# A change to a kernel

A Trainium2 kernel in raw Bass. Each change is traced through the code before it is run; then its result is given, and at the end why.

## The inputs

From the reference program:

~~~python
D_MODEL = 1024
BATCH = 1
SEQ = 2048
DEPTH = 1
A_HEADS = 4
A_DK = 128
A_DV = 128
A_QK = A_HEADS * A_DK
A_WIDTH = A_HEADS * A_DV
CHUNK = 64
B_HEADS = 8
B_KV_HEADS = 2
B_HEAD_DIM = 64
B_GROUP = B_HEADS // B_KV_HEADS
B_WIDTH = B_HEADS * B_HEAD_DIM
B_KV = B_KV_HEADS * B_HEAD_DIM
WINDOW = 128
BLOCK = 128
MIX_WIDTH = A_WIDTH + B_WIDTH
D_FF = -(-8 * D_MODEL // (3 * 256)) * 256
EPS = 1e-6
IN_SIZES = (A_QK, A_QK, A_WIDTH, A_WIDTH, B_WIDTH, B_KV, B_KV)
IN_COLS = sum(IN_SIZES)
SPLITS = tuple(int(s) for s in np.cumsum(IN_SIZES)[:-1])
kernel_name = 'hymba_hgrn2_swa_sink_alibi_block'
_drawn_inputs = setup_inputs
def setup_inputs(seed: int = 0) -> dict:
    key = jax.random.key(seed)
    ks = jax.random.split(key, 13)
    f32 = jnp.float32
    nrm = lambda k, shape, scale: jax.random.normal(k, shape, f32) * scale
    return {
        'x': jax.random.normal(ks[0], (BATCH, SEQ, D_MODEL), f32),
        'ln1_g': 1.0 + nrm(ks[1], (DEPTH, D_MODEL), 0.02),
        'w_in': nrm(ks[2], (DEPTH, D_MODEL, IN_COLS), D_MODEL ** -0.5),
        'lb_logits': nrm(ks[3], (DEPTH + 1, A_QK), 0.1),
        'hgrn_norm_g': 1.0 + nrm(ks[4], (DEPTH, A_WIDTH), 0.02),
        'attn_sinks': nrm(ks[5], (DEPTH, B_HEADS), 0.5),
        'attn_norm_g': 1.0 + nrm(ks[6], (DEPTH, B_WIDTH), 0.02),
        'w_out': nrm(ks[7], (DEPTH, MIX_WIDTH, D_MODEL), MIX_WIDTH ** -0.5),
        'ln2_g': 1.0 + nrm(ks[8], (DEPTH, D_MODEL), 0.02),
        'w_gate': nrm(ks[9], (DEPTH, D_MODEL, D_FF), D_MODEL ** -0.5),
        'w_up': nrm(ks[10], (DEPTH, D_MODEL, D_FF), D_MODEL ** -0.5),
        'w_down': nrm(ks[11], (DEPTH, D_FF, D_MODEL), D_FF ** -0.5),
        'final_g': 1.0 + nrm(ks[12], (D_MODEL,), 0.02),
    }
def setup_inputs(seed=0):
    import zlib
    import numpy as np
    out = dict(_drawn_inputs(seed))
    spreads = {}
    factors = {'lb_logits': 8.0,
     'hgrn_norm_g': 8.0,
     'attn_sinks': 3.336,
     'attn_norm_g': 4.602,
     'ln2_g': 4.975,
     'final_g': 2.888}
    for name, (base, spread) in spreads.items():
        noise = np.random.default_rng([zlib.crc32(name.encode()), seed]).standard_normal(out[name].shape)
        drawn = base * np.exp(spread * noise) if base else spread * noise
        out[name] = __import__('jax').numpy.asarray(drawn.astype(out[name].dtype))
    for name, factor in factors.items():
        out[name] = (out[name] * factor).astype(out[name].dtype)
    return out
~~~

## The kernel

This version passes the check below. Parts that the changes do not touch are left out, as marked.

~~~python
import math
from contextlib import ExitStack
import concourse.bass as bass
from concourse import mybir
F32 = mybir.dt.float32
F32R = mybir.dt.float32r
I32 = mybir.dt.int32
ALU = mybir.AluOpType
ACT = mybir.ActivationFunctionType
AX_X = mybir.AxisListType.X
P = 128
T = 512
TB = T // P
# ... lines 14 to 17 left out
PAIRS = 4
BLOCK = 128
EPS = 1e-6
MASKED = -1e30
STEPS = PAIRS * TB
# ... lines 23 to 35 left out
SCORE, PROBS, P_TURN, PV = 2, 3, 4, 5
# ... lines 37 to 66 left out
    if slot in Q_SLOT:
# ... lines 68 to 77 left out
def step_at(slot, first):
    return slot - first if 0 <= slot - first < STEPS else None
def block_program(nc, x, ln1_g, w_in, lb_logits, hgrn_norm_g, attn_sinks, attn_norm_g, w_out, ln2_g,
                  w_gate, w_up, w_down, final_g, out):
    S, D = x.shape[1], x.shape[2]
# ... lines 83 to 112 left out
    with ExitStack() as ctx:
        def sem(name):
            return ctx.enter_context(nc.semaphore(name))
        def sems(name, n):
            return [sem(f"{name}{i}") for i in range(n)]
        K = 1024
        LOWER, MIDDLE, TOP = 16512, 128 * K, 229344
        ctx.enter_context(nc.sbuf_tensor("memory", [P, (TOP - LOWER) // 4], F32))
        def at(name, shape, offset, dt=F32):
            return nc.alloc_sbuf_tensor_at(name, list(shape), dt, offset=offset)
# ... lines 123 to 137 left out
        dist_at = small_at + 2 * K
        os_at = dist_at + 5 * K
# ... lines 140 to 147 left out
        raw = [at(f"raw{i}", (P, 8, P), raw_at + 4 * K * i) for i in range(2)]
        whi = [at(f"whi{i}", (P, 8, P), whi_at + 4 * K * i, F32R) for i in range(2)]
        wlo = [at(f"wlo{i}", (P, 8, P), wlo_at + 4 * K * i, F32R) for i in range(2)]
        kk = at("kk", (P, 2, KV, T + BLOCK), kk_at, F32R)
        kst = at("kst", (P, TB, P), kst_at)
# ... lines 153 to 160 stand in the diff
        xs = [at(f"xs{i}", (P, D), xs_at + 4 * K * i) for i in range(2)]
        h_main = [at(f"h{b}", (P, D), h_at + 4 * K * b) for b in range(TB)]
        h_last = [at(f"h_last{b}", (P, D), kk_at + 4 * K * b) for b in range(TB)]
        small = [small_at]
        def sb(name, shape):
            place = small[0]
            small[0] += (4 * math.prod(shape[1:]) + 31) // 32 * 32
            assert small[0] <= dist_at
# ... lines 169 to 171 left out
        ga = sb("ga", [P, HEADS]); gb = sb("gb", [P, PAIRS])
# ... lines 173 to 181 left out
        mx = sb("mx", [P, 2]); nm = sb("nm", [P, 2, 2]); nms = sb("nms", [P, 2])
        es = sb("es", [P, 2]); rs = sb("rs", [P, 2, 2]); den = sb("den", [P, 2]); rd = sb("rd", [P, 2])
# ... lines 184 to 192 left out
        oT = [tile(f"oT{i}", 8 + i) for i in range(PAIRS)]
        pr = [tile(f"pr{i}", 12 + i) for i in range(2)]
        pr_dump = tile("pr_dump", 12, (P, D))
        pT = [tile(f"pT{i}", 14 + i) for i in range(2)]
# ... lines 197 to 254 left out
        def wait_u_stored(eng, it, j=7):
# ... lines 256 to 258 left out
        X = [ctx.enter_context(nc.psum_tensor(f"X{i}", [P, T], F32)) for i in range(4)]
        BANKS = ((M[0], M[1], M[2]), (M[3], X[0], X[1]))
        def banks_of(p, g):
            return BANKS[(p + g) % 2]
        def down_banks(p, q):
            return BANKS[(p + q) % 2] + (X[2 + (p + q) % 2],)
        def prep_banks(it, b):
            return ((X[0:2], X[2:4]) if it == 0 else (M[0:2], M[2:4]))[b % 2]
        s_par = sem("s_par")
        s_idn = sem("s_idn")
        s_ini = sem("s_ini")
        s_ini2 = sem("s_ini2")
        s_ini3 = sem("s_ini3")
        s_dst = sem("s_dst")
# ... lines 273 to 300 left out
        s_qhi = sem("s_qhi")
        s_bvT = sem("s_bvT")
        s_vtr = sem("s_vtr")
        s_vals = sem("s_vals")
        s_q = sem("s_q")
# ... lines 306 to 316 stand in the diff
        s_pv = sem("s_pv")
        s_oT = sem("s_oT")
        s_osq = sem("s_osq")
        s_oacc = sem("s_oacc")
        s_ssum = sem("s_ssum")
        s_sroot = sem("s_sroot")
        s_srr = sem("s_srr")
        s_smul = sem("s_smul")
# ... lines 325 to 331 stand in the diff
        s_tg = sem("s_tg")
        s_f = sem("s_f")
        s_cum = sem("s_cum")
        s_inv = sem("s_inv")
        s_key0 = sem("s_key0")
# ... lines 337 to 386 left out
        s_res = sem("s_res")
        s_css = sem("s_css")
        s_csum = sem("s_csum")
        s_croot = sem("s_croot")
        s_crr = sem("s_crr")
# ... lines 392 to 398 stand in the diff
            if slot == K_SLOT:
                eng.wait_ge(s_k, it * 4 + 4)
            elif slot == V_SLOT:
                eng.wait_ge(s_bvT, it + 1)
            elif slot in Q_SLOT:
                eng.wait_ge(s_q, it * 2 * PAIRS + 2 * Q_SLOT.index(slot) + 2)
# ... lines 405 to 433 left out
        def _(sp):
            def load(it, n, src, dst=None):
# ... lines 436 to 438 left out
                sp.dma_start(raw[s][:, :, :] if dst is None else dst, src).then_inc(s_raw[s], 16)
# ... lines 440 to 480 left out
            def load_operand(p, o, part=None):
# ... lines 482 to 489 left out
                if p == 0 and o == T3:
                    sp.wait_ge(s_score, NSB * STEPS)
                if p == 0 and o == T1:
                    sp.wait_ge(s_ptr, NSB * STEPS)
                    sp.wait_ge(s_pv, NSB * STEPS)
# ... lines 495 to 714 left out
        def _(pe):
# ... lines 716 to 758 left out
            def first_group(slot, half):
                tokens = slice(half * 2 * P, (half + 1) * 2 * P)
# ... lines 761 to 767 left out
            def out_a(it, k, first, last_k):
# ... lines 769 to 773 left out
                else:
                    pe.wait_ge(s_yblo, it * PAIRS + k - HEADS + 1)
                pe.wait_ge(s_lo[unit % 2], it * UH + unit // 2 + 1)
                for c in (1, 2, 0, 3):
                    if first and c < 3:
                        wait_group_read(pe, it, {1: 19, 2: 20, 0: 21}[c])
                    if first and c == 3:
                        pe.wait_ge(s_oT, it * PAIRS + PAIRS)
                    last = out_product(M[c][:, :], unit % 2, k, kk, c, first, last_k)
                return last
            def v_values(it):
                pe.wait_ge(s_bvT, it + 1)
                pe.wait_ge(s_h, it * KD)
                for b in range(TB):
                    last = tr(X[1][:, b * P:(b + 1) * P], ivT[:, b * P:(b + 1) * P], ident[:, :])
                last.then_inc(s_vtr, 1)
            def scores(it, i):
# ... lines 791 to 794 left out
                if b == 0:
                    pe.wait_ge(s_q, it * 2 * PAIRS + 2 * p + 2)
                if i:
                    pe.wait_ge(s_bias, it * STEPS + i)
                for par in range(2):
                    for part in range(2):
                        last = mm(X[0][:, par * 2 * BLOCK:(par + 1) * 2 * BLOCK],
                                  qs[p % 2][par][:, b * P:(b + 1) * P],
                                  kk[:, part, p // 2, b * P:b * P + 2 * BLOCK], start=(part == 0), stop=(part == 1))
                last.then_inc(s_score, 1)
            def p_turn(it, i):
# ... lines 806 to 827 stand in the diff
                pe.wait_ge(s_iv, it * HEADS + a + 1)
                if a:
                    pe.wait_ge(s_ya, it * HEADS + a)
                elif it:
                    pe.wait_ge(s_h, it * KD)
                for b in range(TB):
                    last = tr(X[3][:, b * P:(b + 1) * P], ivT[:, b * P:(b + 1) * P], ident[:, :])
                last.then_inc(s_ivtr, 1)
            def keys(it, a):
# ... lines 837 to 842 left out
                for b in range(TB):
                    last = mm(X[2][:, b * P:(b + 1) * P], key[:, b * P:(b + 1) * P],
                              qdec[a % 2][:, b * P:(b + 1) * P], start=True, stop=True)
                last.then_inc(s_a, 1)
            def key_turn(it, a):
                pe.wait_ge(s_kst, it * HEADS + a + 1)
                pe.wait_ge(s_ivt, it * HEADS + a + 1)
                for b in range(TB):
                    last = tr(X[3][:, b * P:(b + 1) * P], kstate[:, b * P:(b + 1) * P], ident[:, :])
                last.then_inc(s_ktr, 1)
            def update(it, a):
                pe.wait_ge(s_kz, it * HEADS + a + 1)
                pe.wait_ge(s_am, it * HEADS + a + 1)
                for b in range(TB):
                    for c in range(2):
                        rows = slice(CHUNK * c, CHUNK * c + CHUNK)
                        last = mm(X[2 + c][:, b * P:(b + 1) * P], kst[rows, b, :], iv[rows, b * P:(b + 1) * P],
                                  start=True, stop=True)
                last.then_inc(s_upd, 1)
            def output(it, a):
                pe.wait_ge(s_st, it * NCH * HEADS + NCH * a + NCH - 1)
                for b in range(TB):
                    mm(X[2][:, b * P:(b + 1) * P], amask[:, b, :], iv[:, b * P:(b + 1) * P],
                       start=(b == 0), stop=False, skip_group_check=True)
                for n in range(NCH):
                    before = state[:, a, :] if n == 0 else st[(n - 1) // 4][:, (n - 1) % 4, :]
                    b, c = divmod(n, 2)
                    last = mm(X[2][CHUNK * c:CHUNK * c + CHUNK, b * P:(b + 1) * P],
# ... lines 871 to 878 left out
            def u_turn(it, j):
# ... lines 880 to 887 left out
                else:
# ... lines 889 to 892 left out
                    else:
                        pe.wait_ge(s_bias, (it + 1) * STEPS + STEPS)
# ... lines 895 to 898 left out
            def slots(it):
                for slot in range(SLOTS):
# ... lines 901 to 916 left out
                    if slot == SWA_SUM:
                        pe.wait_ge(s_oacc, it * (PAIRS - 1) + PAIRS - 1)
# ... lines 919 to 1012 left out
            pe.wait_ge(s_ini, INI)
# ... lines 1014 to 1026 left out
        def _(act):
            A = nc.scalar.activation
            def make_hi(it, n):
                s, k = n % 2, it * UH + n // 2
                act.wait_ge(s_raw[s], k * 16 + 16)
                A(whi[s][:, :, :], raw[s][:, :, :], ACT.Copy).then_inc(s_hi[s], 1)
# ... lines 1033 to 1042 left out
            def x_hi(it, b):
                for half, bank in enumerate(prep_banks(it, b)):
                    act.wait_ge(s_ptr0, it * 2 * TB + 2 * b + half + 1)
                    A(uhi[:, 4 * half:4 * half + 4, b * P:(b + 1) * P],
                      bank[:, :].rearrange("p (c t) -> p c t", c=4), ACT.Copy).then_inc(s_xuhi, 1)
            def head_group(it, a, part, bank):
# ... lines 1049 to 1056 left out
                if part == 2:
                    if a:
                        act.wait_ge(s_ivtr, it * HEADS + a)
                    A(ivT[:, :], bank, ACT.Copy).then_inc(s_iv, 1)
# ... lines 1061 to 1064 left out
            def iv_turn(it, a):
# ... lines 1066 to 1068 left out
                A(iv[:, :], X[3][:, :], ACT.Copy).then_inc(s_ivt, 1)
            def key_turn(it, a):
# ... lines 1071 to 1073 left out
                A(kst[:, :, :], X[3][:, :].rearrange("p (b k) -> p b k", b=TB), ACT.Copy).then_inc(s_kz, 1)
            def output(it, a):
# ... lines 1076 to 1079 left out
                for b in range(TB):
                    tokens = slice(b * P, (b + 1) * P)
                    A(sqo[:, tokens], X[2][:, tokens], ACT.Square, accum_out=oss[:, b:b + 1]).then_inc(s_sq, 1)
# ... lines 1083 to 1088 left out
                    h_root(it - 1)
            def head_mul(it, a):
                act.wait_ge(s_ya, it * HEADS + a + 1)
                A(yhi[:, a, :], gate[a % 2][:, :], ACT.Copy).then_inc(s_yahi, 1)
            def scores(it, i):
# ... lines 1094 to 1102 stand in the diff
            def p_turn(it, i):
# ... lines 1104 to 1110 stand in the diff
                    act.wait_ge(s_oT, it * PAIRS + p + 1)
                    if p >= 2:
                        act.wait_ge(s_oacc, it * (PAIRS - 1) + p - 1)
                    elif it:
                        act.wait_ge(s_hss, it * TB)
                    A(sqs[min(p, 1)][:, :], oT[p][:, :], ACT.Square).then_inc(s_osq, 1)
            def swa_hi(it, p):
                act.wait_ge(s_yb, it * PAIRS + p + 1)
                A(yhi[:, HEADS + p, :], oT[p][:, :], ACT.Copy).then_inc(s_ybhi, 1)
            def u_out(it, j):
# ... lines 1121 to 1125 left out
                else:
                    act.wait_ge(s_score, (it + 1) * STEPS + STEPS)
                    act.wait_ge(s_u, (it + 1) * TB)
                A(u_tile(it, j)[:, :], X[0 if it < NSB - 1 else 2 + j % 2][:, :], ACT.Copy).then_inc(s_uev, 1)
# ... lines 1130 to 1154 left out
            def slots(it):
                for slot in range(SLOTS):
# ... lines 1157 to 1166 left out
                    if slot == V_SLOT:
                        A(ivT[:, :], bank, ACT.Copy).then_inc(s_bvT, 1)
                    if slot == BV_TURN:
                        act.wait_ge(s_vtr, it + 1)
                        act.wait_ge(s_vcar, it + 1)
                        A(vals[:, 1:TB + 1, :], X[1][:, :].rearrange("p (b k) -> p b k", b=TB),
                          ACT.Copy).then_inc(s_vals, 1)
                    if slot == K_SLOT:
                        act.wait_ge(s_kcar, it + 1)
                        for g in range(KV):
                            rows = slice(64 * g, 64 * g + 64)
                            for half in (rows, slice(64 - 64 * g, 128 - 64 * g)):
                                A(kk[half, 0, g, BLOCK:BLOCK + T], bank[rows, :], ACT.Copy).then_inc(s_khi, 1)
                    if slot in Q_SLOT:
                        p = Q_SLOT.index(slot)
                        if p >= 2:
                            act.wait_ge(s_score, it * STEPS + (p - 1) * TB)
                        elif it >= 2:
                            for par in range(2):
                                act.wait_ge(s_us[2 * p + par], 32 * (it - 1))
# ... lines 1187 to 1343 left out
            def row_hi(p, rr):
                act.wait_ge(s_ring[rr % CRING], 32 * row_loads(p, rr))
                hi, _, raw_r = RING[rr % CRING]
                A(hi[:, :, :], raw_r[:, :, :], ACT.Copy).then_inc(s_rowhi, 1)
# ... lines 1348 to 1393 left out
            act.wait_ge(s_ini, INI)
            act.wait_ge(s_ini2, 3)
# ... lines 1396 to 1406 left out
        def _(dve):
            V = nc.vector
            def parameters():
                dve.wait_ge(s_par, 5 * 16)
                V.tensor_tensor(f_mul[:, :], lbl[:, 0, :], lbl[:, 1, :], ALU.max).then_inc(s_ini2, 1)
                dve.wait_ge(s_ini2, 1)
                for l in range(2):
                    V.tensor_tensor(lbs[:, 2 + l, :], lbl[:, l, :], f_mul[:, :], ALU.subtract).then_inc(s_ini2, 1)
                dve.wait_ge(s_ini3, 2)
                V.tensor_tensor(f_add[:, :], lbs[:, 0, :], lbs[:, 1, :], ALU.add).then_inc(s_ini2, 1)
                dve.wait_ge(s_ini2, 4)
                V.reciprocal(f_mul[:, :], f_add[:, :]).then_inc(s_ini2, 1)
                dve.wait_ge(s_ini2, 5)
                V.tensor_tensor(lbs[:, 2, :], lbs[:, 0, :], f_mul[:, :], ALU.mult).then_inc(s_ini2, 1)
                dve.wait_ge(s_ini2, 6)
                V.tensor_scalar(f_mul[:, :], lbs[:, 2, :], -0.5, 0.5, ALU.mult, ALU.add).then_inc(s_ini2, 1)
# ... lines 1423 to 1430 stand in the diff
                V.tensor_tensor(wlo[s][:, :, :], raw[s][:, :, :], whi[s][:, :, :].bitcast(F32),
                                ALU.subtract).then_inc(s_lo[s], 1)
            def x_rn(it, b0, b1):
                n = roots_of(it, b0)
                dve.wait_ge(s_xroot, n)
                V.reciprocal(xrn[:, b0:b1], xnrm[:, b0:b1]).then_inc(s_xr, 1)
            def x_scale(it, b, x):
                dve.wait_ge(s_xr, roots_of(it, b))
                V.scalar_tensor_tensor(out=x[:, :], in0=x[:, :], scalar=xrn[:, b:b + 1], in1=g1row[:, :],
                                       op0=ALU.mult, op1=ALU.mult).then_inc(s_xn, 1)
            def x_lo(it, b):
                columns = slice(b * P, (b + 1) * P)
                for half, bank in enumerate(prep_banks(it, b)):
                    uh, ul = (u[:, 4 * half:4 * half + 4, columns] for u in (uhi, ulo))
                    dve.wait_ge(s_xuhi, it * 2 * TB + 2 * b + half + 1)
                    V.tensor_tensor(ul, bank[:, :].rearrange("p (c t) -> p c t", c=4), uh.bitcast(F32),
                                    ALU.subtract).then_inc(s_xulo, 1)
            def denominators(it, i):
# ... lines 1449 to 1482 stand in the diff
                if part == 0:
                    dve.wait_ge(s_tf, n + 1)
                    V.tensor_scalar(forget[:, :], forget[:, :], f_mul[:, a:a + 1], f_add[:, a:a + 1],
                                    ALU.mult, ALU.add).then_inc(s_f, 1)
# ... lines 1487 to 1489 left out
                    for c in range(NCH):
                        r = slice(c * CHUNK, (c + 1) * CHUNK)
                        last = V.tensor_tensor_scan(cum[w][:, r], forget[:, r], ones[:, 0:CHUNK], 1.0, ALU.mult, ALU.mult)
                    last.then_inc(s_cum, 1)
                if part == 1:
                    dve.wait_ge(s_tq, n + 1)
                    V.scalar_tensor_tensor(out=gateq[:, :], in0=gateq[:, :], scalar=1.0, in1=bank,
                                           op0=ALU.add, op1=ALU.mult).then_inc(s_qs, 1)
# ... lines 1498 to 1500 left out
                    V.scalar_tensor_tensor(out=qdec[w][:, :], in0=gateq[:, :], scalar=0.5, in1=cum[w][:, :],
                                           op0=ALU.mult, op1=ALU.mult).then_inc(s_qdec, 1)
                if part in (1, 2):
                    half = slice((part - 1) * (T // 2), part * (T // 2))
# ... lines 1505 to 1507 left out
                    V.reciprocal(cuminv[:, half], cum[w][:, half]).then_inc(s_inv, 1)
                if part == 3:
                    dve.wait_ge(s_tg, n + 1)
                    V.scalar_tensor_tensor(out=gate[w][:, :], in0=gate[w][:, :], scalar=1.0, in1=bank,
                                           op0=ALU.add, op1=ALU.mult).then_inc(s_gs, 1)
            def keys(it, a):
# ... lines 1514 to 1517 left out
                V.tensor_tensor(amask[:, :, :].bitcast(I32),
                                X[2][:, :].rearrange("p (b c) -> p b c", b=TB).bitcast(I32),
                                causal[:, :].bitcast(I32).rearrange("p (o c) -> p o c", o=1)
                                .broadcast_to([P, TB, P]), ALU.bitwise_and).then_inc(s_am, 1)
            def update(it, a):
# ... lines 1523 to 1529 left out
                for c in range(NCH):
# ... lines 1531 to 1534 left out
                    V.scalar_tensor_tensor(out=st[c // 4][:, c % 4, :], in0=before,
                                           scalar=cum[a % 2][:, last_token:last_token + 1],
                                           in1=X[2 + c % 2][:, (c // 2) * P:(c // 2 + 1) * P],
                                           op0=ALU.mult, op1=ALU.add).then_inc(s_st, 1)
            def head_sum(it, a):
# ... lines 1540 to 1543 left out
                V.reciprocal(hrnrm[:, :], hnrm[:, :]).then_inc(s_arr, 1)
                dve.wait_ge(s_arr, n + 1)
                V.tensor_tensor(sqo[:, :].rearrange("p (b v) -> p b v", b=TB),
                                X[2][:, :].rearrange("p (b v) -> p b v", b=TB),
                                hrnrm[:, :].rearrange("p (b o) -> p b o", o=1).broadcast_to([P, TB, P]),
                                ALU.mult).then_inc(s_y1, 1)
                if it and a == 0:
                    h_rroot(it - 1)
            def head_mul(it, a):
# ... lines 1553 to 1555 left out
                V.scalar_tensor_tensor(out=gate[a % 2][:, :], in0=X[3][:, :], scalar=ga[:, a:a + 1],
                                       in1=gate[a % 2][:, :], op0=ALU.mult, op1=ALU.mult).then_inc(s_ya, 1)
            def head_lo(it, a):
                dve.wait_ge(s_yahi, it * HEADS + a + 1)
                V.tensor_tensor(ylo[:, a, :], gate[a % 2][:, :], yhi[:, a, :].bitcast(F32),
                                ALU.subtract).then_inc(s_yalo, 1)
            def swa_mul(it, p):
                dve.wait_ge(s_osq, it * PAIRS + p + 1)
                V.scalar_tensor_tensor(out=oT[p][:, :], in0=oT[p][:, :], scalar=gb[:, p:p + 1],
                                       in1=X[1][:, :], op0=ALU.mult, op1=ALU.mult).then_inc(s_yb, 1)
            def swa_lo(it, p):
                dve.wait_ge(s_ybhi, it * PAIRS + p + 1)
                V.tensor_tensor(ylo[:, HEADS + p, :], oT[p][:, :], yhi[:, HEADS + p, :].bitcast(F32),
                                ALU.subtract).then_inc(s_yblo, 1)
            def slots(it):
                for slot in range(SLOTS):
                    i = step_at(slot, PROBS)
                    if i is not None:
                        denominators(it, i)
                    mul = head_at(slot, NORM_MUL)
                    if mul is not None:
                        head_mul(it, mul)
                    n = unit_made_at(slot)
                    if n is not None:
# ... lines 1580 to 1582 left out
                    if slot == K_SLOT:
                        dve.wait_ge(s_khi, it * 4 + 4)
                        for g in range(KV):
                            rows = slice(64 * g, 64 * g + 64)
                            for half in (rows, slice(64 - 64 * g, 128 - 64 * g)):
                                V.tensor_tensor(kk[half, 1, g, BLOCK:BLOCK + T], bank[rows, :],
                                                kk[rows, 0, g, BLOCK:BLOCK + T].bitcast(F32),
                                                ALU.subtract).then_inc(s_k, 1)
                    if slot in Q_SLOT:
                        p = Q_SLOT.index(slot)
                        dve.wait_ge(s_qhi, it * PAIRS + p + 1)
                        for par in range(2):
                            rows, others = slice(64 * par, 64 * par + 64), slice(64 - 64 * par, 128 - 64 * par)
                            V.tensor_tensor(qs[p % 2][par][others, :], bank[rows, :],
                                            qs[p % 2][par][rows, :].bitcast(F32), ALU.subtract).then_inc(s_q, 1)
# ... lines 1598 to 1603 stand in the diff
                    if mul is not None:
                        head_lo(it, mul)
                    if slot == SWA_SUM:
                        dve.wait_ge(s_sroot, it + 1)
                        V.reciprocal(srnrm[:, :], snrm[:, :]).then_inc(s_srr, 1)
# ... lines 1609 to 1611 left out
                    i = step_at(slot, PV)
                    if i is not None and i % TB == TB - 1:
                        dve.wait_ge(s_pv, it * STEPS + i + 1)
                        V.tensor_copy(oT[i // TB][:, :], M[3][:, :]).then_inc(s_oT, 1)
                    for offset, step in ((KEYS, keys), (UPDATE, update), (NORM_SUM, head_sum)):
                        a = head_at(slot, offset)
                        if a is not None:
                            step(it, a)
                    if slot == SWA_MUL:
                        swa_lo(it, 0)
                        for p in range(1, PAIRS):
                            swa_mul(it, p)
                        for p in range(1, PAIRS):
# ... lines 1625 to 1640 left out
            def out_b(it):
# ... lines 1642 to 1646 left out
                def add(c):
# ... lines 1648 to 1656 left out
                    V.tensor_tensor(h_of(it)[b][:, columns], x_rows(it, b)[:, columns], bank[:, :],
                                    ALU.add).then_inc(s_h, 1)
                unit(OUT_B + 1)
                if not following:
                    dve.wait_ge(s_score, NSB * STEPS)
# ... lines 1662 to 1694 left out
            def combine(p, o):
# ... lines 1696 to 1703 left out
                V.tensor_tensor(target, pair[0], pair[1], ALU.subtract).then_inc(s_comb, 1)
            def h_sums(it):
                dve.wait_ge(s_hss, it * TB + 2 * TB)
                V.tensor_reduce(hsum[:, :], hss[:, :, :], AX_X, ALU.add).then_inc(s_hsum, 1)
# ... lines 1708 to 1830 left out
            def t_step(j, o):
                top, bottom = (tw[j % 2][:, k, :] for k in range(2))
                left, right = slice(0, T), slice(T, 2 * T)
                if o == 0:
                    dve.wait_ge(s_tl, 16 * (j + 1))
                    V.tensor_tensor(bottom[:, right], bottom[:, right], top[:, right], ALU.subtract).then_inc(s_tc, 1)
                if o == 2:
                    dve.wait_ge(s_tc, 4 * j + 1)
                    V.tensor_tensor(top[:, right], top[:, right], top[:, left], ALU.subtract).then_inc(s_tc, 1)
                if o == 3:
                    dve.wait_ge(s_tc, 4 * j + 2)
                    V.tensor_tensor(top[:, left], top[:, left], bottom[:, right], ALU.add).then_inc(s_tc, 1)
                    dve.wait_ge(s_tc, 4 * j + 3)
                    V.tensor_tensor(bottom[:, left], bottom[:, left], top[:, left], ALU.subtract).then_inc(s_tc, 1)
            def row_lo(p, rr):
                hi, lo, raw_r = RING[rr % CRING]
                dve.wait_ge(s_rowhi, NR * p + rr + 1)
                V.tensor_tensor(lo[:, :, :], raw_r[:, :, :], hi[:, :, :].bitcast(F32), ALU.subtract).then_inc(s_rowlo, 1)
            def residual(p, q, b):
# ... lines 1850 to 1859 left out
                V.tensor_tensor(res[m][b][:, cols], res[m][b][:, cols], down_banks(p, q)[b][:, :],
                                ALU.add).then_inc(s_res, 1)
            def out_sums(p, m):
# ... lines 1863 to 1865 left out
                V.tensor_reduce(csum[:, :], css[:, m, :, :], AX_X, ALU.add).then_inc(s_csum, 1)
            def out_rn(p, m):
                dve.wait_ge(s_croot, 2 * p + m + 1)
                V.reciprocal(rnrm[:, :], nrm[:, :]).then_inc(s_crr, 1)
            def out_scale(p, m, b):
                dve.wait_ge(s_crr, 2 * p + m + 1)
                dve.wait_ge(s_gf, 16 * (p + 1))
                V.scalar_tensor_tensor(out=res[m][b][:, :], in0=res[m][b][:, :], scalar=rnrm[:, b:b + 1],
                                       in1=gfrow[:, :], op0=ALU.mult, op1=ALU.mult).then_inc(s_fin, 1)
# ... lines 1875 to 1908 left out
            dve.wait_ge(s_ini, INI)
            dve.wait_ge(s_dst, DST)
# ... lines 1911 to 1922 left out
        def _(pool):
# ... lines 1924 to 1927 left out
            G.affine_select(out=ident[:, :], in_=ident[:, :], compare_op=ALU.not_equal, fill=1.0, base=0,
                            pattern=[[-1, P]], channel_multiplier=1).then_inc(s_idn, 1)
            G.memset(ones[:, :], 1.0).then_inc(s_ini, 1)
            G.memset(kk[:, :, :, :].bitcast(F32), 0.0).then_inc(s_ini, 1)
# ... lines 1932 to 1954 stand in the diff
            def key_steps(it, a):
                n = it * HEADS + a
                pool.wait_ge(s_f, n + 1)
                if a:
                    pool.wait_ge(s_a, n)
                G.tensor_tensor(key[:, :], ones[:, 0:1].broadcast_to([P, T]), forget[:, :],
                                ALU.subtract).then_inc(s_key0, 1)
                pool.wait_ge(s_key0, n + 1)
                pool.wait_ge(s_inv, 2 * n + 2)
                G.tensor_tensor(key[:, :], key[:, :], cuminv[:, :], ALU.mult).then_inc(s_key, 1)
                pool.wait_ge(s_key, n + 1)
                ends = cum[a % 2][:, :].rearrange("p (c t) -> p c t", c=NCH)[:, :, CHUNK - 1:CHUNK]
                G.tensor_tensor(kstate[:, :].rearrange("p (c t) -> p c t", c=NCH),
# ... lines 1968 to 1980 stand in the diff
                n = it * HEADS + a
                pool.wait_ge(s_o, n + 1)
                pool.wait_ge(s_st, it * (NCH * HEADS) + NCH * (a + 1))
                copy(state[:, a, :], st[1][:, 3, :]).then_inc(s_scar, 1)
            def slots(it):
                for slot in range(SLOTS):
                    if slot == 0:
                        if it:
                            pool.wait_ge(s_score, it * STEPS)
                        copy(keys_all[:, :, 0:BLOCK], keys_all[:, :, T:T + BLOCK].bitcast(F32)).then_inc(s_kcar, 1)
                        if it:
                            pool.wait_ge(s_pv, it * STEPS)
                        copy(vals[:, 0, :], vals[:, TB, :]).then_inc(s_vcar, 1)
                    i = step_at(slot, PROBS)
                    if i is not None:
                        normalise(it, i)
                    for offset, step in ((KEY_PRODUCTS, key_steps), (OUTPUT, carry_state)):
# ... lines 1998 to 2003 stand in the diff
                        pool.wait_ge(s_osq, it * PAIRS + p + 1)
                        if p >= 2:
                            pool.wait_ge(s_oacc, it * (PAIRS - 1) + p - 1)
                        G.tensor_tensor(sqs[0][:, :], sqs[0][:, :], sqs[1][:, :], ALU.add).then_inc(s_oacc, 1)
            def ffn_sums(p, g):
# ... lines 2009 to 2017 left out
                G.tensor_tensor(fs[0][:, :, :], a21, a22, ALU.add).then_inc(s_fs, 1)
                pool.wait_ge(s_fs, 4 * G_ + 1)
                G.tensor_tensor(fs[1][:, :, :], fs[0][:, :, :], a11, ALU.subtract).then_inc(s_fs, 1)
                G.tensor_tensor(a21, a11, a21, ALU.subtract).then_inc(s_fs, 1)
                pool.wait_ge(s_fs, 4 * G_ + 3)
                pool.wait_ge(s_flo, NQ * p + PRODUCTS * g + A12 + 1)
                G.tensor_tensor(a12, a12, fs[1][:, :, :], ALU.subtract).then_inc(s_fs, 1)
# ... lines 2025 to 2047 left out
~~~

## The check

Each version is built for the chip and then run in the instruction-level simulator with its race detector on. The run must end, and the outputs must be finite and agree with the reference within bounds. A version can fail by a data race, a semaphore race, a deadlock, NaN or inf, wrong values, a read of memory that it has not written, or a refusal by the build. The simulator fills memory that was never written with NaN and refuses most reads of bytes that still belong to an earlier tile.

## Change 1, to the kernel above

~~~diff
--- before.py
+++ after.py
@@ -153,8 +153,10 @@
         state = at("state", (P, HEADS, P), state_at)
         g1row = at("g1row", (P, D), g1_at)
         gu = [at(f"gu{i}", (P, T), gu_at + 2 * K * i) for i in range(2)]
-        dist = at("dist", (P, 2 * BLOCK), dist_at)
-        dist0 = at("dist0", (P, 2 * BLOCK), dist_at + K)
+        dist = at("dist", (P, BLOCK), dist_at)
+        dist0 = at("dist0", (P, BLOCK), dist_at + 512)
+        upto_row = at("upto_row", (P, BLOCK), dist_at + K)
+        upto_column = at("upto_column", (P, BLOCK), dist_at + K + 512)
         causal = at("causal", (P, P), dist_at + 2 * K)
         vals = at("vals", (P, TB + 1, KV * 64), dist_at + 2 * K + 512)
         os_ = [at(f"os{i}", (P, D), os_at + 4 * K * i) for i in range(2)]
@@ -306,11 +308,11 @@
         s_score = sem("s_score")
         s_bias = sem("s_bias")
         s_mx = sem("s_mx")
-        s_nm = sem("s_nm")
+        s_fold = sem("s_fold")
         s_nms = sem("s_nms")
         s_exp = sem("s_exp")
         s_den = sem("s_den")
-        s_rd = sem("s_rd")
+        s_pcur = sem("s_pcur")
         s_prob = sem("s_prob")
         s_ptr = sem("s_ptr")
         s_pT = sem("s_pT")
@@ -325,7 +327,7 @@
         s_yb = sem("s_yb")
         s_ybhi = sem("s_ybhi")
         s_yblo = sem("s_yblo")
-        s_dist = sem("s_dist")
+        s_pprev = sem("s_pprev")
         s_tf = sem("s_tf")
         s_tq = sem("s_tq")
         s_iv = sem("s_iv")
@@ -392,7 +394,7 @@
         s_fin = sem("s_fin")
         s_fo = sem("s_fo")
         s_ftr = sem("s_ftr")
-        INI, DST = 9, 4
+        INI, DST = 10, 9
         block = ctx.enter_context(nc.Block())
         def wait_group_read(eng, it, slot):
             a, part = head_part(slot)
@@ -806,22 +808,23 @@
                 pe.wait_ge(s_prob, it * STEPS + i + 1)
                 if i:
                     pe.wait_ge(s_pT, it * STEPS + i)
+                    pe.wait_ge(s_pcur, it * STEPS + i)
                 else:
                     pe.wait_ge(s_vals, it + 1)
-                for n in range(4):
+                for n in range(2):
                     last = tr(X[1][:, n * P:(n + 1) * P], pr[i % 2][:, n * P:(n + 1) * P], ident[:, :])
                 last.then_inc(s_ptr, 1)
             def pv(it, i):
                 p, b = divmod(i, TB)
                 g = p // 2
-                pe.wait_ge(s_pT, it * STEPS + i + 1)
+                pe.wait_ge(s_pprev, it * STEPS + i + 1)
                 if b == 0 and p:
                     pe.wait_ge(s_oT, it * PAIRS + p)
                 for par in range(2):
                     for kb in range(2):
                         last = mm(M[3][64 * par:64 * par + 64, b * P:(b + 1) * P],
                                   vals[:, b + kb, 64 * g:64 * g + 64],
-                                  pT[i % 2][:, (2 * par + kb) * P:(2 * par + kb + 1) * P],
+                                  pT[i % 2][:, (2 * kb + par) * P:(2 * kb + par + 1) * P],
                                   start=(kb == 0), stop=(kb == 1))
                 last.then_inc(s_pv, 1)
             def iv_turn(it, a):
@@ -1094,9 +1097,9 @@
                 w = i % 2
                 act.wait_ge(s_nms, it * STEPS + i + 1)
                 if i:
-                    act.wait_ge(s_den, it * STEPS + i)
+                    act.wait_ge(s_den, 2 * (it * STEPS + i) - 1)
                 for par in range(2):
-                    half = pr[w][:, par * 256:(par + 1) * 256]
+                    half = pr[w][:, par * BLOCK:(par + 1) * BLOCK]
                     A(half, half, ACT.Exp, scale=0.125, bias=nm[:, w, par:par + 1],
                       accum_out=rs[:, w, par:par + 1])
                 A(es[:, :], nms[:, :], ACT.Exp).then_inc(s_exp, 1)
@@ -1104,7 +1107,7 @@
                 act.wait_ge(s_ptr, it * STEPS + i + 1)
                 if i >= 2:
                     act.wait_ge(s_pv, it * STEPS + i - 1)
-                A(pT[i % 2][:, :], X[1][:, :], ACT.Copy).then_inc(s_pT, 1)
+                A(pT[i % 2][:, 0:2 * P], X[1][:, 0:2 * P], ACT.Copy).then_inc(s_pT, 1)
             def pv(it, i):
                 if i % TB == TB - 1:
                     p = i // TB
@@ -1423,8 +1426,9 @@
                 V.tensor_scalar(f_add[:, :], lbs[:, 2, :], 0.5, 0.5, ALU.mult, ALU.add).then_inc(s_ini2, 1)
                 V.tensor_scalar(ga[:, :], ga[:, :], 0.5, None, ALU.mult).then_inc(s_ini2, 1)
                 V.tensor_scalar(nsinks[:, :], sinks[:, :], -1.0, None, ALU.mult).then_inc(s_ini2, 1)
-                V.tensor_copy(causal[:, :].bitcast(I32), causal[:, :]).then_inc(s_ini2, 1)
-                dve.wait_ge(s_ini2, 11)
+                for mask in (causal, upto_column):
+                    V.tensor_copy(mask[:, :].bitcast(I32), mask[:, :]).then_inc(s_ini2, 1)
+                dve.wait_ge(s_ini2, 12)
             def make_lo(it, n):
                 s, k = n % 2, it * UH + n // 2
                 dve.wait_ge(s_hi[s], k + 1)
@@ -1449,34 +1453,45 @@
                 w = i % 2
                 dve.wait_ge(s_exp, it * STEPS + i + 1)
                 V.tensor_tensor(den[:, :], rs[:, w, :], es[:, :], ALU.add).then_inc(s_den, 1)
-                dve.wait_ge(s_den, it * STEPS + i + 1)
+                dve.wait_ge(s_den, 2 * (it * STEPS + i) + 1)
                 if i:
                     dve.wait_ge(s_prob, it * STEPS + i)
-                V.reciprocal(rd[:, :], den[:, :]).then_inc(s_rd, 1)
+                V.reciprocal(rd[:, :], den[:, :]).then_inc(s_den, 1)
             def scores(it, i):
                 p, b = divmod(i, TB)
                 w = i % 2
                 dve.wait_ge(s_score, it * STEPS + i + 1)
                 if i >= 2:
                     dve.wait_ge(s_ptr, it * STEPS + i - 1)
-                if i == 0 and it:
-                    dve.wait_ge(s_dist, it)
-                d = dist0 if b == 0 else dist
+                d = dist0 if it == 0 and b == 0 else dist
+                both = X[0][:, :].rearrange("p (h k) -> p h k", h=2)
+                V.copy_predicated(both[:, :, 0:BLOCK],
+                                  upto_row[:, :].bitcast(I32).rearrange("p (o k) -> p o k", o=1)
+                                  .broadcast_to([P, 2, BLOCK]), both[:, :, BLOCK:2 * BLOCK]).then_inc(s_fold, 1)
+                dve.wait_ge(s_fold, it * STEPS + i + 1)
                 for par in range(2):
                     slope = 2.0 ** -(2 * p + par + 1)
-                    half = slice(par * 256, (par + 1) * 256)
-                    last = V.scalar_tensor_tensor(out=pr[w][:, half], in0=d[:, :], scalar=8.0 * slope,
-                                                  in1=X[0][:, half], op0=ALU.mult, op1=ALU.add)
+                    last = V.scalar_tensor_tensor(out=pr[w][:, par * BLOCK:(par + 1) * BLOCK], in0=d[:, :],
+                                                  scalar=8.0 * slope, in1=both[:, par, 0:BLOCK],
+                                                  op0=ALU.mult, op1=ALU.add)
                 last.then_inc(s_bias, 1)
                 dve.wait_ge(s_bias, it * STEPS + i + 1)
-                V.tensor_reduce(mx[:, :], pr[w][:, :].rearrange("p (h k) -> p h k", h=2), AX_X,
+                V.tensor_reduce(mx[:, :], pr[w][:, 0:2 * BLOCK].rearrange("p (h k) -> p h k", h=2), AX_X,
                                 ALU.max).then_inc(s_mx, 1)
-                dve.wait_ge(s_mx, it * STEPS + i + 1)
+                dve.wait_ge(s_mx, 2 * (it * STEPS + i) + 1)
                 V.scalar_tensor_tensor(out=nm[:, w, :], in0=mx[:, :], scalar=-0.125,
                                        in1=nsinks[:, 2 * p:2 * p + 2], op0=ALU.mult,
-                                       op1=ALU.min).then_inc(s_nm, 1)
-                dve.wait_ge(s_nm, it * STEPS + i + 1)
+                                       op1=ALU.min).then_inc(s_mx, 1)
+                dve.wait_ge(s_mx, 2 * (it * STEPS + i) + 2)
                 V.tensor_tensor(nms[:, :], nm[:, w, :], sinks[:, 2 * p:2 * p + 2], ALU.add).then_inc(s_nms, 1)
+            def p_current(it, i):
+                dve.wait_ge(s_pT, it * STEPS + i + 1)
+                if i >= 2:
+                    dve.wait_ge(s_pv, it * STEPS + i - 1)
+                V.tensor_tensor(pT[i % 2][:, 2 * P:4 * P].rearrange("p (h q) -> p h q", h=2).bitcast(I32),
+                                X[1][:, 0:2 * P].rearrange("p (h q) -> p h q", h=2).bitcast(I32),
+                                upto_column[:, :].bitcast(I32).rearrange("p (o q) -> p o q", o=1)
+                                .broadcast_to([P, 2, P]), ALU.bitwise_and).then_inc(s_pcur, 1)
             def head_group(it, a, part, bank):
                 n = it * HEADS + a
                 w = a % 2
@@ -1598,6 +1613,9 @@
                     i = step_at(slot, SCORE)
                     if i is not None:
                         scores(it, i)
+                    i = step_at(slot, P_TURN)
+                    if i is not None:
+                        p_current(it, i)
                     a, part = head_part(slot)
                     if a is not None:
                         head_group(it, a, part, bank)
@@ -1932,23 +1950,34 @@
             G.memset(vals[:, :, :], 0.0).then_inc(s_ini, 1)
             G.memset(state[:, :, :], 0.0).then_inc(s_ini, 1)
             G.memset(causal[:, :], -1.0).then_inc(s_ini, 1)
-            G.iota(dist[:, :].bitcast(I32), [[1, 2 * BLOCK]], base=-BLOCK, channel_multiplier=-1).then_inc(s_ini, 1)
+            G.iota(dist0[:, :].bitcast(I32), [[1, BLOCK]], base=0, channel_multiplier=-1).then_inc(s_ini, 1)
             pool.wait_ge(s_ini, 6)
             G.affine_select(out=causal[:, :], in_=causal[:, :], compare_op=ALU.is_ge, fill=0.0, base=0,
                             pattern=[[1, P]], channel_multiplier=-1).then_inc(s_ini, 1)
-            G.tensor_copy(dist0[:, :], dist[:, :].bitcast(I32)).then_inc(s_ini, 1)
+            G.tensor_copy(dist[:, :], dist0[:, :].bitcast(I32)).then_inc(s_ini, 1)
             pool.wait_ge(s_ini, 8)
             G.memset(causal[0:CHUNK, CHUNK:P], 0.0).then_inc(s_ini, 1)
-            G.affine_select(out=dist0[:, :], in_=dist0[:, :], compare_op=ALU.is_ge, fill=MASKED, base=BLOCK,
-                            pattern=[[-1, 2 * BLOCK]], channel_multiplier=1).then_inc(s_dst, 1)
-            pool.wait_ge(s_dst, 1)
-            G.affine_select(out=dist[:, :], in_=dist0[:, :], compare_op=ALU.is_ge, fill=MASKED, base=-1,
-                            pattern=[[1, 2 * BLOCK]], channel_multiplier=-1).then_inc(s_dst, 1)
+            G.iota(upto_row[:, :].bitcast(I32), [[1, BLOCK]], base=-BLOCK, channel_multiplier=-1).then_inc(s_ini, 1)
+            pool.wait_ge(s_ini, 10)
+            G.affine_select(out=dist0[:, :], in_=dist[:, :], compare_op=ALU.is_ge, fill=0.0, base=0,
+                            pattern=[[-1, BLOCK]], channel_multiplier=1).then_inc(s_dst, 1)
+            G.tensor_copy(upto_column[:, :], upto_row[:, :].bitcast(I32)).then_inc(s_dst, 1)
             pool.wait_ge(s_dst, 2)
-            G.tensor_copy(dist0[:, BLOCK:2 * BLOCK], dist[:, BLOCK:2 * BLOCK]).then_inc(s_dst, 1)
-            G.memset(dist0[:, 0:BLOCK], MASKED).then_inc(s_dst, 1)
+            G.affine_select(out=upto_column[:, :], in_=upto_column[:, :], compare_op=ALU.is_ge, fill=0.0, base=-1,
+                            pattern=[[1, BLOCK]], channel_multiplier=-1).then_inc(s_dst, 1)
+            pool.wait_ge(s_dst, 3)
+            G.tensor_tensor(dist[:, :], dist0[:, :], upto_column[:, :], ALU.add).then_inc(s_dst, 1)
             pool.wait_ge(s_dst, 4)
-            pool.wait_ge(s_ini, 9)
+            for mask in (upto_row, upto_column):
+                G.memset(mask[:, :], -1.0).then_inc(s_dst, 1)
+            G.affine_select(out=dist0[:, :], in_=dist[:, :], compare_op=ALU.is_ge, fill=MASKED, base=0,
+                            pattern=[[-1, BLOCK]], channel_multiplier=1).then_inc(s_dst, 1)
+            pool.wait_ge(s_dst, 7)
+            G.affine_select(out=upto_row[:, :], in_=upto_row[:, :], compare_op=ALU.is_ge, fill=0.0, base=0,
+                            pattern=[[-1, BLOCK]], channel_multiplier=1).then_inc(s_dst, 1)
+            G.affine_select(out=upto_column[:, :], in_=upto_column[:, :], compare_op=ALU.is_ge, fill=0.0, base=0,
+                            pattern=[[1, BLOCK]], channel_multiplier=-1).then_inc(s_dst, 1)
+            pool.wait_ge(s_dst, 9)
             def copy(out, in_):
                 return G.tensor_tensor(out, in_, ones[:, 0:1].broadcast_to(list(in_.shape)), ALU.mult)
             keys_all = kk[:, :, :, :].rearrange("p r g t -> p (r g) t")
@@ -1968,13 +1997,15 @@
                                 key[:, :].rearrange("p (c t) -> p c t", c=NCH),
                                 ends.broadcast_to([P, NCH, CHUNK]), ALU.mult).then_inc(s_kst, 1)
             def normalise(it, i):
-                pool.wait_ge(s_rd, it * STEPS + i + 1)
-                halves = pr[i % 2][:, :].rearrange("p (h k) -> p h k", h=2)
+                pool.wait_ge(s_den, 2 * (it * STEPS + i) + 2)
+                halves = pr[i % 2][:, 0:2 * BLOCK].rearrange("p (h k) -> p h k", h=2)
                 G.tensor_tensor(halves, halves, rd[:, :].rearrange("p (h o) -> p h o", o=1)
-                                .broadcast_to([P, 2, 2 * BLOCK]), ALU.mult).then_inc(s_prob, 1)
-                if i == (PAIRS - 1) * TB + 1:
-                    pool.wait_ge(s_bias, it * STEPS + i)
-                    copy(dist0[:, :], dist[:, :]).then_inc(s_dist, 1)
+                                .broadcast_to([P, 2, BLOCK]), ALU.mult).then_inc(s_prob, 1)
+            def p_previous(it, i):
+                pool.wait_ge(s_pT, it * STEPS + i + 1)
+                pool.wait_ge(s_pcur, it * STEPS + i + 1)
+                turned, current = pT[i % 2][:, 0:2 * P], pT[i % 2][:, 2 * P:4 * P]
+                G.tensor_tensor(turned, turned, current, ALU.subtract).then_inc(s_pprev, 1)
             def carry_state(it, a):
                 if it + 1 == NSB:
                     return
@@ -1998,6 +2029,9 @@
                         a = head_at(slot, offset)
                         if a is not None:
                             step(it, a)
+                    i = step_at(slot, P_TURN)
+                    if i is not None:
+                        p_previous(it, i)
                     i = step_at(slot, PV + 1)
                     if i is not None and i % TB == TB - 1 and i >= TB:
                         p = i // TB
~~~

### Trace

1. Hunks in order.
- Layout: `dist` and `dist0` shrink to [P,128], and `upto_row` and `upto_column` take the freed 1 KiB.
- Semaphores: `s_nm`, `s_rd`, `s_dist` go, and `s_fold`, `s_pcur`, `s_pprev` come. INI 9→10, DST 4→9.
- PE `p_turn`: 2 transposes into X[1] instead of 4, plus a `s_pcur` wait. `pv` waits `s_pprev` and indexes pT as (2*kb+par).
- Act: `s_den` threshold 2n-1, 128-column exps, half-width pT copy.
- DVE: a second mask conversion, two increments per step on `s_den` and on `s_mx`, `copy_predicated` in X[0], new `p_current`, called after `scores`.
- Pool: new setup chain, `normalise` over 256 columns, dist0 refresh removed, new `p_previous`.

2. Layout bytes. [P,128] F32 is 512 B. The starts are dist_at+0, +512, +1024 and +1536, ending at 2048, where `causal` begins. Nothing overlaps and nothing grows.

3. Is folding two key blocks into one column range sound? Query q takes the current key k if k≤q. It takes the previous key k at distance q-k+128≤127, hence k>q. Each column has exactly one live source. X[0] holds, per par, 128 previous columns and then 128 current ones. `copy_predicated` puts columns 128:256 over 0:128 where `upto_row` is set. `upto_row` keeps base 0 with q-k≥0, so k≤q. Correct.

4. Setup counts on `s_ini`: ones 1, kk 2, vals 3, state 4, causal 5, iota dist0 6. After the wait for 6, the causal select is 7 and the dist copy 8. After the wait for 8, the causal memset is 9 and the `upto_row` iota 10. INI=10 matches.

5. Counts on `s_dst`: dist0 select 1, `upto_column` copy 2, `upto_column` select 3, dist add 4, two memsets 5 and 6, dist0 select 7, two selects 8 and 9. The waits at 2, 3, 4, 7 and 9 separate every producer from its reader. The dist add overwrites `dist`, whose reader (increment 1) was waited for. The memset of `upto_row` follows its copy (increment 2). Every hazard across the Q7 cores has a wait too.

6. Setup values. dist is k-q where k≤q. Elsewhere the select with base -1 keeps k-q-1≥0, giving k-128-q. The sum is right: at q=0, k=1 it is -127. dist0 masks k>q, needed only for the sequence's first block. `d = dist0 if it == 0 and b == 0 else dist` replaces the removed refresh. At it=0, b=0 the old key columns are the memset zeros, so masked scores are finite and exp gives 0. A row keeps at least k=0.

7. Mask encoding. `upto_row` holds -1.0 or 0.0, and read as I32 that is nonzero or zero, enough for a predicate. `upto_column` must be all ones for the AND: `V.tensor_copy(mask[:, :].bitcast(I32), mask[:, :])` turns -1.0 into integer -1. The final wait moves from 11 to 12 for the extra increment. Could the conversion run before Pool finishes? `parameters` has no `s_ini` wait of its own. `dve.wait_ge(s_ini, INI)` is followed directly by `dve.wait_ge(s_dst, DST)`. The call itself is left out.

8. `copy_predicated` operands: data in PSUM, mask in SBUF at partition 0, fp32 output to PSUM. The Trainium skill's PSUM page allows one PSUM tensor input and 4-byte writes; both hold if the destination is not counted as an input. Source and destination columns are disjoint. Whether the builder takes an I32 mask is not printed.

9. X[0] reuse. The fold completes before the bias ops through `wait_ge(s_fold, it*STEPS+i+1)`. PE `scores` for i≥1 waits `s_bias` ≥ it*16+i, so both the fold's write and the bias read are over. For i=0 PE waits `s_q`, incremented by DVE after the preceding iteration's scores. The last bias completion was itself waited for by DVE.

10. Doubled semaphores, n=it*16+i. `s_mx`: reduce 2n+1, stt 2n+2; the waits are exactly these. `s_den`: add 2n+1, reciprocal 2n+2. Pool waits 2n+2. Act waits 2n-1, the add of step n-1; at i=1, it=0 that is 1. One engine raises each, in order, so no threshold is met by a wrong increment. `rd` is overwritten after `s_prob` ≥ n. At i=0 of a later iteration, DVE has waited `s_pT` of step 15, hence its `s_ptr` and `s_prob`.

11. X[1]. PE transposes two 128-column halves. Act copies, then DVE `p_current` waits `s_pT` ≥ n+1, so the two readers do not collide in the bank. PE at step i waits both `s_pT` and `s_pcur` ≥ n. After step 15, who next writes X[1]? The SWA_SUM work waits `s_oacc`; that needs `s_osq`, `s_oT`, `s_pv` of step 15, `s_pprev` and `s_pcur`. Ordered.

12. pT. Act writes 0:256, DVE writes 256:512, both after `s_pv` ≥ n-1 for i≥2. At i<2 of a later iteration DVE has waited `s_pv` of step 15 for its oT copy, and Act has waited `s_oT`. Pool's in-place subtract waits `s_pT` and `s_pcur`, and `pv` waits `s_pprev`. Values: the AND keeps k≤q on partition k, column q (select q-k≥0), and the subtract leaves k>q, exact in fp32. `pv` at kb=0 reads columns par*128 (previous) with `vals[:, b]`; kb=1 reads 256+par*128 with `vals[:, b+1]`. Correct.

13. Can new waits close a cycle? In slot s, DVE runs denominators(s-3), scores(s-2), p_current(s-4). p_current needs Act's copy and PE's turn, which needs `s_prob`(s-4) and `s_pcur`(s-5), both from slot s-1. Act's exp of s-2 needs DVE `scores`, placed before `p_current`. PE `pv`(s-5) needs Pool's `p_previous` of slot s-1. That one sits behind `key_steps` and `carry_state`, whose needs (`s_f`, `s_a`, `s_inv`, `s_o`, `s_st`) look like work of the same or earlier slots. The order inside Act's and PE's slots is left out; no printed line closes a cycle.

14. End of the phase. T1 loading waits all of `s_ptr` and `s_pv`, which imply Pool's and DVE's pT writes. Any later overlay of the dist region is not printed.

15. Weighing. The counts, masks, layouts and bank hand-overs agree. The riskiest new access is DVE's read of X[1], closed by `pe.wait_ge(s_pcur, it * STEPS + i)` and the `s_pT` wait. What remains is slot-order deadlock and the builder's view of the predicated copy. A pass is forecast.

Verdict before the run: it passes the check (chance of passing: 83 in 100).

### Result

The version passed the check. It also gave the right result on a Trainium2 chip.

## Why change 1 passed

A near version failed with a data race:

~~~text
PsumBankConflict: PSUM bank conflict (core 0): DVE READ(X1) and the earlier Activation READ(X1) both use PSUM bank 5, partitions 0-31, and nothing orders them: the earlier instruction is Activation instruction #43 and engine DVE is only synchronized with Activation instructions through #41.
Prior Instruction I-13950 : ACT Activation wait:S[s_ptr]>=1 out=[dt.float32@pT0_135_set:[[512, 128], [1, 256]]] in=[dt.float32@X1_set:[[512, 128], [1, 256]], 0, 1, 0] func=ActivationFunctionType.Copy  update:S[s_pT]++1
[cut]
~~~

From that version to this one:

~~~diff
--- before.py
+++ after.py
@@ -1486,5 +1486,5 @@
                 V.tensor_tensor(nms[:, :], nm[:, w, :], sinks[:, 2 * p:2 * p + 2], ALU.add).then_inc(s_nms, 1)
             def p_current(it, i):
-                dve.wait_ge(s_ptr, it * STEPS + i + 1)
+                dve.wait_ge(s_pT, it * STEPS + i + 1)
                 if i >= 2:
                     dve.wait_ge(s_pv, it * STEPS + i - 1)
~~~

The place where this could most easily have broken is the new second reader of X[1]. After PE's `last.then_inc(s_ptr, 1)`, Act copies `X[1][:, 0:2 * P]` into pT, and DVE's `p_current` reads the same columns. `dve.wait_ge(s_pT, it * STEPS + i + 1)` holds DVE until Act's copy has completed. The next PE write waits for both readers at i≥1: `s_pT` and `pe.wait_ge(s_pcur, it * STEPS + i)`. So Act's next copy, behind the next `s_ptr`, also follows DVE's read.

The near version waited on `s_ptr` in `p_current`. One PE increment then released both readers. The message names the Act copy with `wait:S[s_ptr]>=1` and a DVE read of X1, both in bank 5 on partitions 0-31, with DVE synchronized with Activation only through #41, not #43. That is step i=0 of it=0.

The deciding rule stands in the message and in the Trainium skill's PSUM page: two engines may not access one bank and quadrant at once, reads against reads included. The skill reports `PSUM_COLLISION` and mostly wrong data for colliding readers, so the near version would likely harm a chip run; not run there. The passing version was right on the chip.

The trace in hindsight. Step 11 decided it: it ordered DVE's read behind Act's copy through `s_pT`, and step 15 named that read as the riskiest access. Recounted: `s_ini` reaches 10, `s_dst` 9, `s_ini2` 12, and 2n-1 is the add of step n-1. Step 7 rested on the left-out call of `parameters`, step 8 left open the I32 mask, and step 13 lacked the order of Act's and PE's slots. The result settles the latter two: the build took `copy_predicated` and nothing deadlocked. The pass also fits step 7's assumed wait before the mask conversion, without showing the line.

To carry over. When a change gives a PSUM bank and quadrant a second reader on another engine, check that one of the two readers is ordered after the other's completion, not only after the producer's semaphore, and that the next writer is ordered after both.
